# A change to a kernel

A Trainium2 kernel in raw Bass. Each change is traced through the code before it is run; then its result is given, and at the end why.

## The inputs

From the reference program:

~~~python
D_MODEL = 1024
BATCH = 1
SEQ = 512
DEPTH = 2
CTX_LEN = 256
GRID_W = 64
EPS = 1e-6
FOURIER_GROUPS = 4
FOURIER_GD = 64
FOURIER_W = FOURIER_GROUPS * FOURIER_GD
ATT_HEADS = 8
ATT_KV_HEADS = 2
ATT_GROUP = ATT_HEADS // ATT_KV_HEADS
HEAD_DIM = 64
ATT_W = ATT_HEADS * HEAD_DIM
ATT_KV_W = ATT_KV_HEADS * HEAD_DIM
HG_HEADS = 4
HG_DK = 64
HG_DV = 64
HG_W = HG_HEADS * HG_DK
MIX_W = FOURIER_W + ATT_W + HG_W
OFF_FOURIER = 0
OFF_Q = OFF_FOURIER + FOURIER_W
OFF_K = OFF_Q + ATT_W
OFF_V = OFF_K + ATT_KV_W
OFF_FF = OFF_V + ATT_KV_W
OFF_FB = OFF_FF + HG_W
OFF_I = OFF_FB + HG_W
OFF_HQ = OFF_I + HG_W
OFF_G = OFF_HQ + HG_W
PROJ_W = OFF_G + HG_W
D_FF = -(-8 * D_MODEL // (3 * 256)) * 256
ROPE_THETA = 10000.0
Q_BLOCK = 128
HG_CHUNK = 64
N_EVEN = (DEPTH + 1) // 2
N_ODD = DEPTH // 2
D_FF_2 = 2816
NORM_EPS = 1e-6
ATTN_HEADS = 8
ATTN_WIDTH = ATTN_HEADS * HEAD_DIM
ROT_DIM = HEAD_DIM // 4
ROPE_THETA_2 = 500000.0
MOBA_BLOCK = 256
MOBA_TOPK = 3
MOBA_Q_CHUNK = 32
def setup_inputs(seed=0):
    out = dict(first_inputs(seed))
    for name, value in second_inputs(seed + 1).items():
        if name != "x":
            out[name + "_2"] = value
    return out
def setup_inputs(seed=0):
    import zlib
    import numpy as np
    out = dict(_drawn_inputs(seed))
    spreads = {}
    factors = {'q_norm': 8.0,
     'k_norm': 8.0,
     'hg_norm': 4.688,
     'lru_gate_a_b_2': 39.458,
     'lru_gate_x_b_2': 8.0}
    for name, (base, spread) in spreads.items():
        noise = np.random.default_rng([zlib.crc32(name.encode()), seed]).standard_normal(out[name].shape)
        drawn = base * np.exp(spread * noise) if base else spread * noise
        out[name] = __import__('jax').numpy.asarray(drawn.astype(out[name].dtype))
    for name, factor in factors.items():
        out[name] = (out[name] * factor).astype(out[name].dtype)
    return out
~~~

## The kernel

This version passes the check below. Parts that the changes do not touch are left out, as marked.

~~~python
import numpy as np
import concourse.bass as bass
from concourse import mybir
F32 = mybir.dt.float32
F32R = mybir.dt.float32r
U8 = mybir.dt.uint8
ALU = mybir.AluOpType
ACT = mybir.ActivationFunctionType
AX_X = mybir.AxisListType.X
P = 128
D = 1024
NC = D // P
SEQ, CTX = 512, 256
TOK = SEQ + CTX
BANK = 512
DEPTH = 2
# ... lines 17 to 23 stand in the diff
SH_A, SC_A, G_A, SH_F, SC_F, G_F = (NC * j for j in range(6))
UF, UQ, UK, UV, UFF, UFB, UI, UHQ, UG, UN = 0, 2, 6, 7, 8, 10, 12, 14, 16, 18
# ... lines 26 to 31 left out
    at, n = {}, 0
# ... lines 33 to 37 left out
        at[name] = n
# ... lines 39 to 42 left out
    at, n = {}, 0
# ... lines 44 to 53 left out
def ffn_stages(name):
    return [s for g, nk in enumerate(GROUPS[name]) for s in ((f"{name}.up{g}", nk), (f"{name}.down{g}", 4))]
FIRST, N_PANELS = panel_starts()
FOUR = FIRST["ff1.down2"]
SEVENS = {FIRST[up] + i: (up, i) for up in SEVEN for i in range(GROUPS[up[:-4]][int(up[-1])])}
# ... lines 59 to 65 stand in the diff
    n = earlier_of(n)
    if n not in SEVENS:
        return "panel", n
    up, i = SEVENS[n]
# ... lines 70 to 76 left out
def split_steps():
    at, n, wide = {}, 1, wide_starts()
    for i in range(N_PANELS):
        at[i] = []
# ... lines 81 to 95 left out
    first = FIRST["out0"]
    at["mo"] += [n for n in at[first] if n == first + 2]
    at[first] = [n for n in at[first] if n != first + 2]
    for first in late_starts():
# ... lines 100 to 107 left out
PARTS = [slice(0, SEQ // 2), slice(SEQ // 2, SEQ), slice(0, SEQ)]
# ... lines 109 to 124 left out
        self.sem, self.by, self.n, self.at, self.final = sem, by, 0, {}, False
    def up(self, instruction, *keys):
        instruction.then_inc(self.sem, self.by)
        self.n += self.by
        for key in keys:
            self.at[key] = self.n
# ... lines 131 to 145 left out
def program(nc, xT, cvec, cols, panels, ada_panels, w_four, lru_gates, mats, rope1, rope2, dft_x, dft_c, masks,
# ... lines 147 to 149 left out
    block_summed = Signal(semaphore("block_summed"))
    matmul_done = Signal(semaphore("matmul_done"))
    panel_high = Signal(semaphore("panel_high"))
    panel_low = Signal(semaphore("panel_low"))
    scalar_wrote = Signal(semaphore("scalar_wrote"))
    vector_wrote = Signal(semaphore("vector_wrote"))
# ... lines 156 to 168 left out
    B, T, H, L, A, V, G = (block_summed, matmul_done, panel_high, panel_low, scalar_wrote, vector_wrote,
# ... lines 170 to 173 left out
    base = 4352
    class Shelf:
        def __init__(self, at):
            self.at = at
        def take(self, name, shape, dt=F32):
            t = nc.alloc_sbuf_tensor_at(name, shape, dt, offset=self.at)
            self.at += -(-int(np.prod(shape[1:])) * (1 if dt is U8 else 4) // 32) * 32
            assert self.at <= base + 219 * 1024 - 256, (name, self.at)
            return t
    keep = Shelf(base)
    X = keep.take("X", [P, NC, TOK])
# ... lines 185 to 193 stand in the diff
    stats = keep.at
# ... lines 195 to 204 stand in the diff
    RC = keep.take("RC", [P, TOK // P])
    cv = keep.take("cv", [P, NC, 32])
    HM = keep.take("HM", [P, 4])
    sh = keep.take("sh", [P, NC, 32])
# ... lines 209 to 211 left out
    first = -(-keep.at // 256) * 256
    shelf = Shelf(first)
    ring_start = [shelf.take(f"ada_start{s}", [P, NC, 2 * P]) for s in range(6)]
    mix1 = []
    for l in range(DEPTH):
        shelf = Shelf(first if l == 0 else base + 219 * 1024 - 256 - UN * TOK * 4)
        b = {"U": shelf.take(f"U_{l}", [P, UN, TOK])}
        top = shelf.at if l == 0 else first
        shelf = Shelf(top)
# ... lines 221 to 225 left out
        shelf = Shelf(top)
# ... lines 227 to 238 left out
        shelf = Shelf(loop)
# ... lines 240 to 252 left out
        shelf = Shelf(top)
# ... lines 254 to 264 left out
        shelf = Shelf(top)
# ... lines 266 to 272 left out
        shelf = Shelf(ad)
# ... lines 274 to 279 left out
    def seven_buffers(name, at, n, order, lower_left):
        shelf, half, b = Shelf(at), n // 2, {}
        for k in order:
            if k == "XL":
                XE = nc.alloc_sbuf_tensor_at(f"XE_{name}", [P, NC, n], F32, offset=shelf.at)
# ... lines 285 to 288 left out
        low, high, lo, hi = slice(0, NC // 2), slice(NC // 2, NC), slice(0, half), slice(half, n)
# ... lines 290 to 292 left out
            b["TE"][t] = nc.alloc_sbuf_tensor_at(f"{t}E_{name}", [P, NC // 2, half], F32, offset=shelf.at)[:]
            b["TL"][t] = shelf.take(f"{t}L_{name}", [P, NC // 2, half], F32R)[:]
        b["F"] = {t: nc.alloc_sbuf_tensor_at(f"F{t}_{name}", [P, NC // 2, half], F32, offset=o)
                  for t, o in zip(("11", "12", "22"), (shelf.at - 6 * 16 * half, shelf.at - 4 * 16 * half, shelf.at - 2 * 16 * half))}
        b["F"]["21"] = nc.alloc_sbuf_tensor_at(f"F21_{name}", [P, NC // 2, half], F32,
                                               offset=lower_left)
        for t, ks, ns in (("B11", low, lo), ("B12", low, hi), ("B21", high, lo), ("B22", high, hi), ("t4", low, hi)):
            b["TH"][t], b["TL"][t], b["TE"][t] = b["XH"][:, ks, ns], b["XL"][:, ks, ns], XE[:, ks, ns]
        return b
    ffn = {"ff0": seven_buffers("ff0", first, TOK, ("XH", "XL", "HH", "HL"),
                                first + (2 * NC + GROUPS["ff0"][0]) * 4 * TOK),
           "ff1": seven_buffers("ff1", first, SEQ, ("HH", "HL", "XH", "XL"), base + 219 * 1024 - 256 - 4 * 4 * PANEL)}
    shelf = Shelf(first)
    YS = [shelf.take(f"YS{s}", [P, SEQ]) for s in range(2)]
# ... lines 307 to 312 stand in the diff
            b = {"Y": shelf.take(f"Y_{name}", [P, NC, SEQ])}
# ... lines 314 to 319 stand in the diff
        U, V2 = low.take(f"U2_{l}", [P, 2 * NC, SEQ]), high.take(f"U2b_{l}", [P, more, SEQ])
        b = {"U": [U[:, c, :] for c in range(2 * NC)] + [V2[:, c, :] for c in range(more)]}
# ... lines 322 to 345 left out
    def emit(te, ac, ve, gp, sp):
# ... lines 347 to 358 left out
        def col(name, j=0, n=1):
            return C[:, j + COL[name]:j + COL[name] + n]
# ... lines 361 to 364 left out
        def sp_panels():
            for n in range(N_PANELS):
# ... lines 367 to 374 left out
                if n >= 2:
                    sp.wait_ge(*L[n - 2])
# ... lines 377 to 379 left out
        def sp_quarters(n):
# ... lines 381 to 384 left out
            sp.wait_ge(*V[(up, "a2", i)])
            load(0)
            sp.wait_ge(*V[(up, "a3 low", i)])
            load(3)
            sp.wait_ge(*V[(up, "A22 low", i)])
            load(2)
            sp.wait_ge(*L[n - 2])
# ... lines 392 to 410 left out
        def sp_hgrn_panels(l):
# ... lines 412 to 416 left out
            for q in range(2 * sum(HG_STEPS[l])):
                s, h = q % len(pieces), q % 2
                if q >= len(pieces):
                    sp.wait_ge(*T[(name, "half", q - len(pieces))])
# ... lines 421 to 429 left out
        def ve_split(n):
            s = slot_of(n)
            ve.wait_ge(*H[n])
            L.up(ve.tensor_tensor(WL[s].rearrange("p k n -> p (k n)"), raw[:, n % 2, :],
                                  WH[s].bitcast(F32).rearrange("p k n -> p (k n)"), ALU.subtract), n)
        def te_gemm(name, n, nk, XH, XL, ctx, ready, evac, beside=None, start=0):
            p0 = FIRST[name]
            for p in range(start, n):
                s = slot_of(p0 + p)
                te.wait_ge(*L[p0 + p])
                for j in range(2):
                    if beside:
                        beside(p, j)
                    m = 2 * p + j
                    wait_bank(j)
                    if ctx:
                        wait_bank(2 + j)
                    for k in range(nk):
                        if m == 0:
                            ready(k)
                        for q, (w, x) in enumerate(((WH, XH), (WH, XL), (WL, XH))):
                            st, end = k == 0 and q == 0, k == nk - 1 and q == 2
                            lhsT = w[s][:, k, j * P:(j + 1) * P]
                            t = te.matmul(PS[:, j, :], lhsT, x[:, k, 0:SEQ], start=st, stop=end)
                            if ctx:
                                t = te.matmul(PS[:, 2 + j, 0:CTX], lhsT, x[:, k, SEQ:TOK], start=st, stop=end)
                    B.up(t, (name, m))
                    if j == 1:
                        B.mark(("panel", p0 + p))
                    evac(m, j)
                if beside:
                    beside(p, 2)
        def te_first(name, XH, XL, ready, beside, evac):
            p0 = FIRST[name]
            for k in range(NC):
                beside(k)
                ready(k)
                for j in range(2):
                    if k == 0:
                        te.wait_ge(*L[p0])
# ... lines 470 to 480 left out
        def te_product(to, s, j, k, XH, XL, cols, last, first=0):
# ... lines 482 to 485 left out
        def te_wide(name, stage, n, XH, XL, evac, before, place, beside=None):
            p0 = FIRST[name]
            def opened(m):
                te.wait_ge(*L[p0 + m // 2])
# ... lines 490 to 527 left out
        def te_late(name, nk, XH, XL, ready, evac, before, begun=0, lead=2):
            p0 = FIRST[name]
            def products(m, h, ks):
                first = first_k(m)
                if ks[0] == first:
                    te.wait_ge(*L[p0 + m // 2])
# ... lines 534 to 583 left out
        def ac_gemm(name, n, evac, beside=None, taken=()):
            for p in range(n):
                if FIRST[name] + p not in ENTERED and p not in taken:
                    for q in SPLITS[FIRST[name] + p]:
                        ac_split(q)
                for j in range(2):
                    if beside:
                        beside(p, j)
                    evac(2 * p + j, j)
                if beside:
                    beside(p, 2)
        def ve_gemm(name, n, evac, beside=None, taken=()):
            for p in range(n):
                if FIRST[name] + p not in ENTERED and p not in taken:
                    for q in SPLITS[FIRST[name] + p]:
                        ve_split(q)
                for j in range(2):
                    if beside:
                        beside(p, j)
                    evac(2 * p + j, j)
                if beside:
                    beside(p, 2)
# ... lines 606 to 651 left out
        def ve_normed(name, XH, XL, ctx, gain, shift, ahead=None, after=None, kept=False):
# ... lines 653 to 682 left out
        def ac_normed(name, XH, ctx, shift, free=None, store=None):
# ... lines 684 to 763 left out
        def ac_enter1(name, run, XH, norm_ctx, shift, store=None):
# ... lines 765 to 772 left out
        def ve_enter1(name, run, XH, XL, norm_ctx, gain, shift, kept=False):
# ... lines 774 to 792 left out
        def gp_ada(name, into, signal, panel, back=None):
# ... lines 794 to 824 left out
        def ve_ada_bias(name, panel, m, n=2):
# ... lines 826 to 1034 left out
                        V.up(ve.tensor_copy(b["U"][:, 2 * at + m, SEQ:TOK], PS[:, 2 + j, 0:CTX]), (name, "c", m))
# ... lines 1036 to 1511 left out
                    V.up(ve.tensor_copy(b["U"][:, UF + m, a:a + n], src), (name, "u", a, m))
# ... lines 1513 to 1518 left out
            te_attend(name, b, attention1_tiles(l), lambda c, h, q0: b["U"][rows(h), UQ + c, q0:q0 + P],
                      lambda c, h, k0, n: b["KK"][(c // 2 + h) % 2][rows(h), k0:k0 + n],
                      lambda c, h, kt: b["VT"][:, kt, rows(c // 2)], None, AxialQueries(l),
                      MOD // 2 if l == 0 else None, opening=lambda: te_mixed(l))
# ... lines 1523 to 1527 left out
            ve_attend(name, b, attention1_tiles(l), lambda c, q0: b["U"][:, UQ + c, q0:q0 + P], None,
                      score_scale(l, 1), AxialQueries(l), None, MOD // 2 if l == 0 else None, lambda: ve_mixed_out(l))
# ... lines 1530 to 1889 left out
                        V.up(ve.tensor_copy(S[:, 1], new), (name, "S", d))
# ... lines 1891 to 1939 left out
        def ve_square_sum(name, key, u, n, first=False):
# ... lines 1941 to 1943 left out
            V.up(ve.tensor_tensor(SS[:, 0:n], SS[:, 0:n], SQ[u][:, 0:n], ALU.add), (name, "SS"), key + ("added",))
# ... lines 1945 to 1954 left out
        def te_out1(l):
            b, name, ctx = mix1[l], f"wo{l}", l == 0
            N = TOK if ctx else SEQ
            def products(m, k):
                s, to, cut = slot_of(FIRST[name] + m // 2), out_bank(l, m), slice(m % 2 * P, (m % 2 + 1) * P)
                if k == 0:
                    te.wait_ge(*L[FIRST[name] + m // 2])
# ... lines 1962 to 2017 left out
        def ve_out1(l):
# ... lines 2019 to 2026 left out
            if l:
                for q in SPLITS[FIRST[name] + 1]:
# ... lines 2029 to 2035 stand in the diff
            def store(c):
                k = c % (NC // 2)
                low, high = (b["F"][f"{c // (NC // 2) + 1}{j}"] for j in (1, 2))
                pieces = [(0, half, 0, low[:, k, :]), (half, SEQ, 0, high[:, k, 0:SEQ - half])]
# ... lines 2040 to 2045 left out
        def ve_token_sum(name, b, t):
            F, E = b["F"], b["TE"]
# ... lines 2048 to 2054 stand in the diff
                ve.wait_ge(*B[(f"{name}.up0", 2 * GROUPS[name][0] - 1)])
            V.up(ve.tensor_tensor(E[t], a[:], c[:], op), (name, t, "sum"))
        def ac_tokens(name, b, t):
            ac.wait_ge(*V[(name, "t2" if t == "t1" else t, "sum")])
            A.up(ac.activation(b["TH"][t], b["TE"][t], ACT.Copy), (name, t, "H"))
        def ve_tokens(name, b, t):
# ... lines 2061 to 2066 stand in the diff
            def product(f, i):
# ... lines 2068 to 2074 stand in the diff
                B.up(mm, (up, f, i))
            def rows_two(i):
                te.wait_ge(*V[(up, "A22 low", i)])
                te.wait_ge(*V[(up, "C22", i)])
                te.wait_ge(*V[(name, "t4", "L")])
                product("Q4", i)
                bank(6 + i % 2, V, up, "C21", i)
            def first_row(i):
                te.wait_ge(*L[p0 + i])
                te.wait_ge(*A[(up, "s2", i)])
                product("P3", i)
# ... lines 2086 to 2091 stand in the diff
                product("P1", i)
                wait_bank(i % 2)
# ... lines 2094 to 2097 left out
                te.wait_ge(*V[(up, "a2 low", i)])
                te.wait_ge(*A[(up, "s0", i)])
# ... lines 2100 to 2102 left out
                for f in ("P5", "P7") if i else ("P7", "P5"):
                    if f == "P5":
                        te.wait_ge(*V[(up, "a1 low", i)])
                        te.wait_ge(*A[(up, "s1", i)])
                    else:
                        te.wait_ge(*V[(up, "a3 low", i)])
                        wait_bank(6 + i % 2)
                    product(f, i)
# ... lines 2111 to 2125 stand in the diff
                if i == 0:
                    ac.wait_ge(*B[freed_by(p0 + 1)])
# ... lines 2128 to 2134 stand in the diff
                A.up(ac.activation(b["s0"], PS[:, 4 + i % 2, 0:half], ACT.Copy), (up, "s0", i))
# ... lines 2136 to 2142 stand in the diff
                    ac_seven_ahead(up, i + 1)
                ac.wait_ge(*B[(up, "P6", i)])
                if i >= 2:
                    ac.wait_ge(*V[(up, "C21", i - 2)])
# ... lines 2147 to 2158 stand in the diff
                if i:
                    ac.wait_ge(*V[(up, "C22", i - 1)])
                A.up(ac.activation(b["s2"], PS[:, 4 + i % 2, 0:half], ACT.Copy, scale=-1.0), (up, "s2", i))
                if i + 1 < n:
                    ac_seven_a2(up, i + 1)
            ac_split(p0 + n)
            ac_seven_gate(up, n - 1, b, half, N)
            ac_seven_hidden(up, n - 1, b)
        def ac_seven_gate(up, i, b, half, N):
            ac.wait_ge(*B[(up, "P3", i)])
            A.up(ac.activation(b["G"][i % 2][:, half:N], PS[:, 4 + i % 2, 0:half], ACT.Silu), (up, "silu high", i))
        def ac_seven_hidden(up, i, b):
# ... lines 2171 to 2206 stand in the diff
                if i:
                    ve.wait_ge(*V[(up, "hidden", i - 1)])
                V.up(ve.tensor_tensor(U[:, half:N], PS[:, 6 + i % 2, 0:half], b["s2"], ALU.add), (up, "C22", i))
            def lower_left(i):
                ve.wait_ge(*B[(up, "Q4", i)])
                ve.wait_ge(*A[(up, "s1", i)])
                V.up(ve.tensor_tensor(U[:, 0:half], PS[:, 6 + i % 2, 0:half], b["s1"][i % 2], ALU.add), (up, "C21", i))
# ... lines 2214 to 2216 left out
                V.up(ve.tensor_tensor(b["G"][i % 2], b["G"][i % 2], U[:, 0:N], ALU.mult), (up, "hidden", i))
            def hidden_low(i):
                ve.wait_ge(*A[(up, "HH", i)])
# ... lines 2220 to 2226 stand in the diff
                if i >= 2:
                    ve.wait_ge(*V[(up, "HL", i - 2)])
                V.up(ve.tensor_tensor(b["G"][i % 2][:, 0:half], PS[:, i % 2, 0:half], b["s0"], ALU.add), (up, "C11", i))
# ... lines 2230 to 2255 left out
        def te_ffn1(l):
            name, ctx, n = f"ff{l}", l == 0, TOK if l == 0 else SEQ
            b = ffn[name]
            for g, nk in enumerate(GROUPS[name]):
                up, down = f"{name}.up{g}", f"{name}.down{g}"
                def evac_up(m, to):
# ... lines 2262 to 2266 left out
                def evac_down(m, j):
# ... lines 2268 to 2281 left out
        def ac_ffn1(l):
# ... lines 2283 to 2287 left out
            for g, nk in enumerate(GROUPS[name]):
                up, down = f"{name}.up{g}", f"{name}.down{g}"
                def evac_up(m, j):
                    c = m // 2
                    if j == 0:
# ... lines 2293 to 2296 left out
                        elif g:
                            ac.wait_ge(*V[(f"{name}.up{g - 1}", "HL", GROUPS[name][g - 1] - 1)])
                        for a, e, q in spans(ctx):
                            src = b["GA"][:, a:e] if raw else PS[:, bank_of(g, m) + 2 * q, 0:e - a]
# ... lines 2301 to 2305 left out
                def evac_down(m, j):
                    if g == len(GROUPS[name]) - 1:
                        ac.wait_ge(*V[(down, "x", m)])
                        if m >= 2:
                            ac.wait_ge(*V[(down, "square", m - 2, "added")])
                        A.up(ac.activation(SQ[j][:, 0:n], X[:, m, 0:n], ACT.Square), (down, "square", m))
                        ac_raw("wi1", mix1[1]["XH"], m, True, gain_of(1, SC_A))
                def beside_down(p, j):
                    later = f"{name}.up{g + 1}"
                    if j == 0 and later in SEVEN:
                        if g == 0 and p < 3:
                            ac_tokens(name, b, ("t1", "t3", "t2")[p])
                        if p == 3:
                            ac_seven_ahead(later, 0)
                            ac_seven_a2(later, 0)
# ... lines 2321 to 2328 left out
        def ve_ffn1(l):
# ... lines 2330 to 2333 left out
            for g, nk in enumerate(GROUPS[name]):
                up, down = f"{name}.up{g}", f"{name}.down{g}"
# ... lines 2336 to 2339 left out
                def evac_up(m, j):
# ... lines 2341 to 2352 left out
                                t = ve.scalar_tensor_tensor(b["GA"][:, a:e], SQ[0][:, a:e], shb[:, 2 + q:3 + q],
                                                            b["GA"][:, a:e], ALU.add, ALU.mult)
                            else:
                                t = ve.tensor_tensor(b["GA"][:, a:e], PS[:, bank_of(g, m) + 2 * q, 0:e - a],
                                                     b["GA"][:, a:e], ALU.mult)
# ... lines 2358 to 2361 left out
                def beside_down(p, j):
                    later = f"{name}.up{g + 1}"
                    if j == 0 and later in SEVEN:
                        if g == 0 and p == 2:
                            ve_token_sum(name, b, "t4")
                        if g == 0 and p < 3:
                            ve_tokens(name, b, ("t1", "t3", "t2")[p])
                        if p == 3:
                            ve_seven_sums(later, 0)
                            ve_seven_ahead(later, 0)
                            ve_seven_more(later, 0)
                            ve_seven_a2(later, 0)
                def evac_down(m, j):
# ... lines 2375 to 2378 left out
                def beside_up(p, j):
                    if (p, j) in ((2, 2), (3, 1)):
                        for t in ("t1",) if p == 2 else ("t3", "t2"):
                            ve_token_sum(name, b, t)
# ... lines 2383 to 2390 left out
        def ac_last_result(m, h):
            ac.wait_ge(*V[("ff1.down2", "x", m, h)])
            ac_half_square("fin", m, h, X[:, m, :])
        def ve_last_result(m, h):
            cols, down = PARTS[h], "ff1.down2"
            ve.wait_ge(*B[(down, m, h)])
            V.up(ve.scalar_tensor_tensor(X[:, m, cols], PS[:, late_bank(m, h), cols], mod[:, 1, m + G_F, 0:1],
                                         X[:, m, cols], ALU.mult, ALU.add), (down, "x", m, h))
        RN = YS[0]
# ... lines 2400 to 2425 left out
        def ac_boundary(before, producer, result, stage, high, store=None):
# ... lines 2427 to 2474 left out
        def ve_boundary(before, producer, result, stage, low, start, x):
# ... lines 2476 to 2525 left out
            if late:
# ... lines 2527 to 2530 left out
                ve.wait_ge(*A[(stage, "RS")])
        def ac_high(stage, XH, g):
            def high(c, h):
                cols = PARTS[h]
# ... lines 2535 to 2537 left out
        def ve_low(stage, XH, XL, g):
            def low(c, h):
                cols = PARTS[h]
                ve.wait_ge(*A[(stage, "XH", c, h)])
                V.up(ve.scalar_tensor_tensor(XL[:, c, cols], X[:, c, cols], col("pre", g * NC + c),
                                             XH[:, c, cols].bitcast(F32), ALU.mult, ALU.subtract), (stage, "XL", c, h))
            return low
        def ve_final(name):
            def x(c, h):
                cols = PARTS[h]
# ... lines 2548 to 2550 left out
        def ve_post(name, before, g, src):
            def start(c, h):
                cols = PARTS[h]
# ... lines 2554 to 2558 left out
            def x(c, h):
                cols = PARTS[h]
# ... lines 2561 to 2563 left out
        def ac_down_result(name):
            def result(m, h):
                ac.wait_ge(*V[(f"{name}.down2", "x", m, h)])
                ac_half_square(f"{name}.y", m, h, ffn[name]["Y"][:, m, :])
            return result
        def ve_down_result(name):
            def result(m, h):
                Y, cols, down = ffn[name]["Y"], PARTS[h], f"{name}.down2"
                ve.wait_ge(*B[(down, m, h)])
# ... lines 2573 to 2577 left out
        def te_ffn2(name, before):
            b = ffn[name]
            for g, nk in enumerate(GROUPS[name]):
                up, down = f"{name}.up{g}", f"{name}.down{g}"
                def evac_up(m, to):
                    bank(to, V, up, "gated" if m % 2 == 0 else "up" if g == 0 and m < 4 else "hidden", m // 2)
                def evac_down(m, to):
                    bank(to, V, down, "x", m)
                def evac_late(m, h, to):
                    bank(to, V, down, "x", m, h)
# ... lines 2588 to 2594 stand in the diff
                else:
                    te_late(down, nk, whole(b["HH"]), whole(b["HL"]), ready, evac_late, f"{name}.y")
        def ac_ffn2(name):
            b, gate = ffn[name], gates_of(name)
            for g, nk in enumerate(GROUPS[name]):
                up, down = f"{name}.up{g}", f"{name}.down{g}"
# ... lines 2601 to 2606 left out
                def evac_up(m, j):
                    if g or m >= 4:
                        (high if j else silu)(m // 2)
                    elif m == 0:
# ... lines 2611 to 2619 stand in the diff
            for g, nk in enumerate(GROUPS[name]):
                up, down = f"{name}.up{g}", f"{name}.down{g}"
                def gated(c):
# ... lines 2623 to 2625 left out
                    elif g:
                        ve.wait_ge(*V[(f"{name}.up{g - 1}", "HL", GROUPS[name][g - 1] - 1)])
                    V.up(ve.tensor_tensor(gate(c), PS[:, place(2 * c) if g == 0 else 0, :], RN[:], ALU.mult),
                         (up, "gated", c))
                def low(c):
                    ve.wait_ge(*A[(up, "HH", c)])
                    V.up(ve.tensor_tensor(b["HL"][:, c, :], gate(c), b["HH"][:, c, :].bitcast(F32), ALU.subtract),
                         (up, "HL", c))
# ... lines 2634 to 2638 left out
                        V.up(ve.tensor_tensor(SQ[c][:, 0:SEQ], PS[:, place(2 * c + 1), :], RN[:], ALU.mult), (up, "up", c))
# ... lines 2640 to 2645 left out
                def evac_up(m, j):
# ... lines 2647 to 2662 left out
                def evac_down(m, j):
                    ve.wait_ge(*B[(down, m)])
                    if g == 0:
# ... lines 2666 to 2674 stand in the diff
            return lambda c: ffn[name]["Y"][:, c, :]
        def chunk_of(l, m):
            return m if l else (m + 12) % 20
        def gp_in2():
            b = mix2[0]
            gp.wait_ge(*B[("panel", FIRST["a0.down2"] + 3)])
# ... lines 2681 to 2706 left out
                V.up(ve.tensor_tensor(b["U"][chunk_of(l, m)], PS[:, (place if l else place_two)(m), :], RN[:],
                                      ALU.mult), (name, "u", m))
# ... lines 2709 to 2801 left out
        def ve_beside_in(m):
# ... lines 2803 to 2810 left out
            if 6 <= m < 10:
                c = m - 6
                x, src = b["lru_x"][:, c, :], b["U"][c + 12]
# ... lines 2814 to 2853 left out
                V.up(ve.tensor_tensor(b["U"][c + 12], b["lru_r"][:, c, :], b["U"][c + 16], ALU.mult),
                     ("lru", c, "out"))
# ... lines 2856 to 2863 left out
                G.up(gp.tensor_tensor(SQ[0][:, 0:SEQ], b["U"][i], b["tab"][:, 0, :], ALU.mult))
                gp.wait_ge(*G.now())
                gp.wait_ge(*V[("mo", "sin", i)])
                G.up(gp.tensor_tensor(b["U"][i], (SQ[1], SS)[i % 2][:, 0:SEQ], SQ[0][:, 0:SEQ], ALU.add),
                     ("mo", "rotated", i))
# ... lines 2869 to 2876 left out
        def te_begin_out(g, s):
# ... lines 2878 to 2882 left out
            if pair == 0 and m == 0:
                te.wait_ge(*V[("out0", "XL", k)])
            if k == 0:
                te.wait_ge(*L[p0 + pair])
# ... lines 2887 to 2894 left out
        def ac_begin_out(pair):
            for m in (2 * pair, 2 * pair + 1):
                ac.wait_ge(*T[("out0", "begun", m)])
# ... lines 2898 to 2912 left out
        def ve_half2(k):
            b = mix2[0]
            ve.wait_ge(*A[("out0", "XH", k)])
# ... lines 2916 to 2966 left out
                    V.up(ve.tensor_tensor(mix2[0]["U"][result_chunk(0, m)][:, cols], PS[:, late_bank(m, h), cols],
                                          begun(m)[:, cols], ALU.add), (name, "x", m, h))
# ... lines 2969 to 3130 left out
        base = h * HD
        for first, w in pairs:
# ... lines 3133 to 3162 left out
    a2 = (pos.astype(f)[:, None] * inv).T
# ... lines 3164 to 3191 left out
    low, high = w[:, :, :NC // 2], w[:, :, NC // 2:]
# ... lines 3193 to 3196 left out
    out, at = [], 0
    for g, nk in enumerate(GROUPS[name]):
# ... lines 3199 to 3209 left out
    cols = np.concatenate([
        chunks(a["b_ada"]), two(a["q_norm"]).T, two(a["k_norm"]).T, two(a["hg_norm"]).T, chunks(a["hg_lb_logits"]),
        chunks(a["final_norm"]), chunks(a["norm_pre_2"]), chunks(a["norm_post_2"]), chunks(a["lru_conv_w_2"][0]),
        chunks(a["lru_conv_b_2"][0]), chunks(a["lru_gate_a_b_2"].reshape(-1)),
        chunks(a["lru_gate_x_b_2"].reshape(-1)), chunks(a["lru_lambda_2"][0]), chunks(a["c_conv_w_2"][0]),
    ], 1)
# ... lines 3216 to 3250 left out
~~~

## The check

Each version is built for the chip and then run in the instruction-level simulator with its race detector on. The run must end, and the outputs must be finite and agree with the reference within bounds. A version can fail by a data race, a semaphore race, a deadlock, NaN or inf, wrong values, a read of memory that it has not written, or a refusal by the build. The simulator fills memory that was never written with NaN and refuses most reads of bytes that still belong to an earlier tile.

## Change 1, to the kernel above

~~~diff
--- before.py
+++ after.py
@@ -17,7 +17,8 @@
 HD = 64
 DFF = 2816
 GROUPS = {f"{s}{l}": [8, 8, 6] for s in ("ff", "a", "b") for l in range(2)} | {"ff0": [4, 6, 6, 6]}
-SEVEN = {f"ff0.up{g}" for g in (1, 2, 3)} | {f"ff1.up{g}" for g in (1, 2)}
+SECOND = [f"{s}{l}" for l in range(DEPTH) for s in ("a", "b")]
+SEVEN = {f"ff0.up{g}" for g in (1, 2, 3)} | {f"{name}.up{g}" for name in ["ff1"] + SECOND for g in (1, 2)}
 PANEL = NC * 2 * P
 EPS = 1e-6
 MOD = 6 * NC
@@ -59,7 +60,12 @@
 def slot_of(n):
     if n < FOUR or FIRST["in0"] + 4 <= n < FIRST["out0"]:
         return n % 2
-    return (n - FIRST["in0"]) % 4 if n < FIRST["out0"] else (n - FIRST["out0"]) % 4
+    base = FIRST["in0"] if n < FIRST["out0"] else FIRST["out0"]
+    for name in SECOND:
+        first = FIRST[f"{name}.up0"]
+        if first + 4 <= n < FIRST[f"{name}.down2"]:
+            return (2 if (first - base) % 4 == 0 else 0) + (n - first) % 2
+    return (n - base) % 4
 def earlier_of(n):
     return max((q for q in range(n) if slot_of(q) == slot_of(n)), default=None)
 def freed_by(n):
@@ -185,9 +191,10 @@
     raw = keep.take("raw", [P, 2, PANEL])
     WH = [keep.take(f"WH{s}", [P, NC, 2 * P], F32R) for s in range(2)]
     WL = [keep.take(f"WL{s}", [P, NC, 2 * P], F32R) for s in range(2)]
-    SH = nc.alloc_sbuf_tensor_at("SH", [P, 8, BANK], F32R, offset=keep.at - 4 * 4 * PANEL)
-    SL = nc.alloc_sbuf_tensor_at("SL", [P, 8, BANK], F32R, offset=keep.at - 2 * 4 * PANEL)
-    SE = nc.alloc_sbuf_tensor_at("SE", [P, 8, BANK], F32, offset=keep.at - 2 * 4 * PANEL)
+    slots_at = [keep.at - 4 * 4 * PANEL, base + 219 * 1024 - 256 - 4 * 4 * PANEL]
+    SH, SL = ([nc.alloc_sbuf_tensor_at(f"{k}{i}", [P, 8, BANK], F32R, offset=at + o) for i, at in enumerate(slots_at)]
+              for k, o in (("SH", 0), ("SL", 2 * 4 * PANEL)))
+    SE = [nc.alloc_sbuf_tensor_at(f"SE{i}", [P, 8, BANK], F32, offset=at + 2 * 4 * PANEL) for i, at in enumerate(slots_at)]
     C = keep.take("C", [P, NCOL])
     M = keep.take("M", [P, mats.shape[1], P])
     mod = keep.take("mod", [P, DEPTH, MOD, 2])
@@ -195,10 +202,9 @@
     SQ = [keep.take(f"SQ{s}", [P, TOK]) for s in range(2)]
     SS = keep.take("SS", [P, TOK])
     RS = keep.take("RS", [P, TOK])
-    for s in (2, 3):
-        top = Shelf(base + 219 * 1024 - 256 - (4 - s) * 2 * 4 * PANEL)
-        WH.append(top.take(f"WH{s}", [P, NC, 2 * P], F32R))
-        WL.append(top.take(f"WL{s}", [P, NC, 2 * P], F32R))
+    top = Shelf(slots_at[1])
+    for W, k in ((WH, "WH"), (WL, "WL")):
+        W.extend(top.take(f"{k}{s}", [P, NC, 2 * P], F32R) for s in (2, 3))
     eps = keep.take("eps", [P, 1])
     one = keep.take("one", [P, 1])
     spare = keep.take("spare", [P, 1])
@@ -307,6 +313,8 @@
     second = shelf.at
     tile = 4 * NC * SEQ
     mix2 = []
+    def b_at(start, n):
+        return start + n * tile
     for l in range(DEPTH):
         for name in (f"a{l}", f"b{l}"):
             shelf = Shelf(second)
@@ -314,6 +322,21 @@
             for k in ("HH", "XH", "XL", "HL"):
                 b[k] = shelf.take(f"{k}_{name}", [P, NC, SEQ], F32R)
             b["GA"] = shelf.take(f"GA_{name}", [P, SEQ])
+            half = SEQ // 2
+            b |= {"G": [b["GA"][:], RS[:, 0:SEQ]], "U": SS, "s0": SQ[0][:, 0:half], "s2": SQ[0][:, half:SEQ],
+                  "s1": [SQ[1][:, 0:half], SQ[1][:, half:SEQ]]}
+            XE = nc.alloc_sbuf_tensor_at(f"XE_{name}", [P, NC, SEQ], F32, offset=b_at(second, 3))
+            shelf = Shelf(slots_at[1 - slot_of(FIRST[f"{name}.up1"]) // 2])
+            b["F"], b["TH"], b["TL"], b["TE"] = {}, {}, {}, {}
+            for t, f in (("t1", "11"), ("t2", "12"), ("t3", "22")):
+                b["F"][f] = nc.alloc_sbuf_tensor_at(f"F{f}_{name}", [P, NC // 2, half], F32, offset=shelf.at)
+                b["TH"][t] = shelf.take(f"{t}H_{name}", [P, NC // 2, half], F32R)[:]
+                b["TE"][t] = nc.alloc_sbuf_tensor_at(f"{t}E_{name}", [P, NC // 2, half], F32, offset=shelf.at)[:]
+                b["TL"][t] = shelf.take(f"{t}L_{name}", [P, NC // 2, half], F32R)[:]
+            b["F"]["21"] = shelf.take(f"F21_{name}", [P, NC // 2, half])
+            lower, upper, lo, hi = slice(0, NC // 2), slice(NC // 2, NC), slice(0, half), slice(half, SEQ)
+            for t, ks, ns in (("B11", lower, lo), ("B21", upper, lo), ("B22", upper, hi), ("t4", lower, hi)):
+                b["TH"][t], b["TL"][t], b["TE"][t] = b["XH"][:, ks, ns], b["XL"][:, ks, ns], XE[:, ks, ns]
             ffn[name] = b
         more = (4, 8)[l]
         low, high = Shelf(second), Shelf(second + 4 * tile)
@@ -2029,7 +2052,10 @@
                     ve_split(q)
             ve_gemm(name, 4, evac, None, (0, 1) if l else ())
         def op(up, q):
-            return q if slot_of(FIRST[up] - 1) == 0 else (q + 4) % 8
+            return q if slot_of(FIRST[up] - 1) % 2 == 0 else (q + 4) % 8
+        def planes(up):
+            k = slot_of(FIRST[up]) // 2
+            return SH[k], SL[k], SE[k]
         def quarter(n, q, width=1):
             return raw[:, n % 2, q * BANK:(q + width) * BANK]
         def ac_kept(name, b, half, shift):
@@ -2048,7 +2074,7 @@
             a, c, op = {"t1": (F["11"], F["12"], ALU.subtract), "t3": (F["12"], F["22"], ALU.subtract),
                         "t2": (E["t3"], F["11"], ALU.subtract), "t4": (E["t2"], F["21"], ALU.add)}[t]
             if t == "t1":
-                ve.wait_ge(*A[(name, "F", NC - 1)])
+                ve.wait_ge(*(V if name in SECOND else A)[(name, "F", NC - 1)])
             if t == "t2":
                 ve.wait_ge(*V[(name, "t3", "sum")])
             if t == "t4":
@@ -2061,6 +2087,7 @@
             ve.wait_ge(*A[(name, t, "H")])
             V.up(ve.tensor_tensor(b["TL"][t], b["TE"][t], b["TH"][t].bitcast(F32), ALU.subtract), (name, t, "L"))
         def te_seven(up, n, b, half):
+            SH_, SL_, _ = planes(up)
             p0, name = FIRST[up], up[:-4]
             banks = {"P1": lambda i: 4 + i % 2, "P2": lambda i: i % 2, "P7": lambda i: 6 + i % 2}
             banks |= {"P6": banks["P1"], "P5": banks["P1"], "P3": banks["P1"], "Q4": banks["P7"]}
@@ -2068,7 +2095,7 @@
                 q, t = FACTORS[f]
                 first = f in ("P1", "P2", "P7")
                 for k in range(NC // 2):
-                    for r, (w, x) in enumerate(((SH, "TH"), (SH, "TL"), (SL, "TH"))):
+                    for r, (w, x) in enumerate(((SH_, "TH"), (SH_, "TL"), (SL_, "TH"))):
                         mm = te.matmul(PS[:, banks[f](i), 0:half], w[:, op(up, q), k * P:(k + 1) * P], b[x][t][:, k, :],
                                        start=first and k == 0 and r == 0, stop=k == NC // 2 - 1 and r == 2,
                                        skip_group_check=not first)
@@ -2086,6 +2113,9 @@
                 bank(4 + i % 2, A, up, "silu high", i)
             for t in ("t1", "t2", "t3"):
                 te.wait_ge(*V[(name, t, "L")])
+            if name in SECOND:
+                for t in ("B11", "B21", "B22"):
+                    te.wait_ge(*V[(name, t, "L")])
             for i in range(n):
                 te.wait_ge(*V[(up, "A1 low", i)])
                 wait_bank(4 + i % 2)
@@ -2111,15 +2141,18 @@
             first_row(n - 1)
             rows_two(n - 1)
         def ac_seven_ahead(up, i):
+            SH_, _, _ = planes(up)
             n = FIRST[up] + i
             ac.wait_ge(*panel_landed[n % 2][n])
             ac.wait_ge(*B[(up, "P2", i - 1) if i else freed_by(n)])
-            A.up(ac.activation(SH[:, op(up, 4):op(up, 4) + 2, :].rearrange("p q n -> p (q n)"), quarter(n, 0, 2), ACT.Copy),
+            A.up(ac.activation(SH_[:, op(up, 4):op(up, 4) + 2, :].rearrange("p q n -> p (q n)"), quarter(n, 0, 2), ACT.Copy),
                  (up, "A1 high", i))
         def ac_seven_a2(up, i):
+            SH_, _, SE_ = planes(up)
             ac.wait_ge(*V[(up, "a4", i)])
-            A.up(ac.activation(SH[:, op(up, 6), :], SE[:, op(up, 6), :], ACT.Copy), (up, "a2 high", i))
+            A.up(ac.activation(SH_[:, op(up, 6), :], SE_[:, op(up, 6), :], ACT.Copy), (up, "a2 high", i))
         def ac_seven(up, n, b, half, N):
+            SH_, _, SE_ = planes(up)
             p0 = FIRST[up]
             for i in range(n):
                 G_ = b["G"][i % 2]
@@ -2128,7 +2161,7 @@
                 else:
                     ac.wait_ge(*B[(up, "P5", i - 1)])
                 ac.wait_ge(*V[(up, "a1", i)])
-                A.up(ac.activation(SH[:, op(up, 1), :], SE[:, op(up, 7), :], ACT.Copy), (up, "a1 high", i))
+                A.up(ac.activation(SH_[:, op(up, 1), :], SE_[:, op(up, 7), :], ACT.Copy), (up, "a1 high", i))
                 ac.wait_ge(*B[(up, "P1", i)])
                 if i:
                     ac.wait_ge(*V[(up, "C11", i - 1)])
@@ -2136,7 +2169,7 @@
                 if i:
                     ac.wait_ge(*B[(up, "P7", i - 1)])
                 ac.wait_ge(*V[(up, "a3", i)])
-                A.up(ac.activation(SH[:, op(up, 0), :], quarter(p0 + i, 3), ACT.Copy), (up, "a3 high", i))
+                A.up(ac.activation(SH_[:, op(up, 0), :], quarter(p0 + i, 3), ACT.Copy), (up, "a3 high", i))
                 ac.wait_ge(*V[(up, "C11", i)])
                 A.up(ac.activation(G_[:, 0:half], G_[:, 0:half], ACT.Silu), (up, "silu low", i))
                 if i + 1 < n:
@@ -2147,12 +2180,12 @@
                 A.up(ac.activation(b["s1"][i % 2], PS[:, 4 + i % 2, 0:half], ACT.Copy, scale=-1.0), (up, "s1", i))
                 if i:
                     ac.wait_ge(*B[(up, "Q4", i - 1)])
-                A.up(ac.activation(SH[:, op(up, 2), :], quarter(p0 + i, 2), ACT.Copy), (up, "A22 high", i))
+                A.up(ac.activation(SH_[:, op(up, 2), :], quarter(p0 + i, 2), ACT.Copy), (up, "A22 high", i))
                 if i:
                     ac_seven_gate(up, i - 1, b, half, N)
                 elif up[-1] == "1":
                     ac_tokens(up[:-4], b, "t4")
-                A.up(ac.activation(SH[:, op(up, 3), :], quarter(p0 + i, 1), ACT.Copy), (up, "a4 high", i))
+                A.up(ac.activation(SH_[:, op(up, 3), :], quarter(p0 + i, 1), ACT.Copy), (up, "a4 high", i))
                 if i:
                     ac_seven_hidden(up, i - 1, b)
                 ac.wait_ge(*B[(up, "P5", i)])
@@ -2171,36 +2204,41 @@
             ac.wait_ge(*V[(up, "hidden", i)])
             A.up(ac.activation(b["HH"][:, i, :], b["G"][i % 2], ACT.Copy), (up, "HH", i))
         def ve_seven_sums(up, i):
+            _, _, SE_ = planes(up)
             n = FIRST[up] + i
             ve.wait_ge(*panel_landed[n % 2][n])
             if i == 0:
                 ve.wait_ge(*B[freed_by(n)])
             else:
                 ve.wait_ge(*V[(up, "a1 low", i - 1)])
-            V.up(ve.tensor_tensor(SE[:, op(up, 7), :], quarter(n, 3), quarter(n, 2), ALU.add), (up, "a1", i))
+            V.up(ve.tensor_tensor(SE_[:, op(up, 7), :], quarter(n, 3), quarter(n, 2), ALU.add), (up, "a1", i))
             ve.wait_ge(*V[(up, "a1", i)])
             V.up(ve.tensor_tensor(quarter(n, 3), quarter(n, 3), quarter(n, 0), ALU.add), (up, "a3", i))
         def ve_seven_ahead(up, i):
+            SH_, SL_, _ = planes(up)
             n = FIRST[up] + i
             ve.wait_ge(*A[(up, "A1 high", i)])
-            V.up(ve.tensor_tensor(SL[:, op(up, 4):op(up, 4) + 2, :].rearrange("p q n -> p (q n)"), quarter(n, 0, 2),
-                                  SH[:, op(up, 4):op(up, 4) + 2, :].rearrange("p q n -> p (q n)").bitcast(F32), ALU.subtract),
+            V.up(ve.tensor_tensor(SL_[:, op(up, 4):op(up, 4) + 2, :].rearrange("p q n -> p (q n)"), quarter(n, 0, 2),
+                                  SH_[:, op(up, 4):op(up, 4) + 2, :].rearrange("p q n -> p (q n)").bitcast(F32), ALU.subtract),
                  (up, "A1 low", i))
         def ve_seven_more(up, i):
+            _, _, SE_ = planes(up)
             n = FIRST[up] + i
             if i:
                 ve.wait_ge(*B[(up, "P6", i - 1)])
-            V.up(ve.tensor_tensor(SE[:, op(up, 6), :], SE[:, op(up, 7), :], quarter(n, 0), ALU.add), (up, "a2", i))
+            V.up(ve.tensor_tensor(SE_[:, op(up, 6), :], SE_[:, op(up, 7), :], quarter(n, 0), ALU.add), (up, "a2", i))
             ve.wait_ge(*V[(up, "a2", i)])
-            V.up(ve.tensor_tensor(quarter(n, 1), quarter(n, 1), SE[:, op(up, 6), :], ALU.add), (up, "a4", i))
+            V.up(ve.tensor_tensor(quarter(n, 1), quarter(n, 1), SE_[:, op(up, 6), :], ALU.add), (up, "a4", i))
         def ve_seven_a2(up, i):
+            SH_, SL_, SE_ = planes(up)
             ve.wait_ge(*A[(up, "a2 high", i)])
-            V.up(ve.tensor_tensor(SL[:, op(up, 6), :], SE[:, op(up, 6), :], SH[:, op(up, 6), :].bitcast(F32), ALU.subtract), (up, "a2 low", i))
+            V.up(ve.tensor_tensor(SL_[:, op(up, 6), :], SE_[:, op(up, 6), :], SH_[:, op(up, 6), :].bitcast(F32), ALU.subtract), (up, "a2 low", i))
         def ve_seven(up, n, b, half, N):
+            SH_, SL_, SE_ = planes(up)
             p0, U = FIRST[up], b["U"]
             def low(f, q, src, i):
                 ve.wait_ge(*A[(up, f"{f} high", i)])
-                return ve.tensor_tensor(SL[:, op(up, q), :], src, SH[:, op(up, q), :].bitcast(F32), ALU.subtract)
+                return ve.tensor_tensor(SL_[:, op(up, q), :], src, SH_[:, op(up, q), :].bitcast(F32), ALU.subtract)
             def lower_right(i):
                 ve.wait_ge(*B[(up, "P7", i)])
                 ve.wait_ge(*A[(up, "s2", i)])
@@ -2220,7 +2258,7 @@
                 V.up(ve.tensor_tensor(b["HL"][:, i, :], b["G"][i % 2], b["HH"][:, i, :].bitcast(F32), ALU.subtract),
                      (up, "HL", i))
             for i in range(n):
-                V.up(low("a1", 1, SE[:, op(up, 7), :], i), (up, "a1 low", i))
+                V.up(low("a1", 1, SE_[:, op(up, 7), :], i), (up, "a1 low", i))
                 V.up(low("a3", 0, quarter(p0 + i, 3), i), (up, "a3 low", i))
                 ve.wait_ge(*B[(up, "P2", i)])
                 ve.wait_ge(*A[(up, "s0", i)])
@@ -2588,7 +2626,7 @@
                 if g == 0:
                     te_wide(up, name, nk, whole(b["XH"]), whole(b["XL"]), evac_up, before, place)
                 else:
-                    te_gemm(up, nk, NC, b["XH"], b["XL"], False, lambda k: None, evac_up)
+                    te_seven(up, nk, b, SEQ // 2)
                 ready = lambda k: te.wait_ge(*V[(up, "HL", k)])
                 if g < len(GROUPS[name]) - 1:
                     te_gemm(down, 4, nk, b["HH"], b["HL"], False, ready, evac_down)
@@ -2611,9 +2649,43 @@
                         for step in (silu, high):
                             for c in range(2):
                                 step(c)
-                ac_gemm(up, nk, evac_up)
+                def beside_down(p, j):
+                    if j:
+                        return
+                    if g == 0 and p == 0:
+                        ac.wait_ge(*B[(f"{name}.up0", 2 * GROUPS[name][0] - 1)])
+                        for t in ("B11", "B21", "B22"):
+                            ac_entered_half(name, b, t)
+                    if g == 0 and p == 1:
+                        ac.wait_ge(*V[(name, "B11", "L")])
+                        ac_tokens(name, b, "t1")
+                    if g == 0 and p == 2:
+                        ac.wait_ge(*V[(name, "B22", "L")])
+                        ac_tokens(name, b, "t3")
+                        ac_tokens(name, b, "t2")
+                    if p == 3:
+                        ac_seven_ahead(f"{name}.up{g + 1}", 0)
+                        ac_seven_a2(f"{name}.up{g + 1}", 0)
+                if g:
+                    ac_seven(up, nk, b, SEQ // 2, SEQ)
+                else:
+                    ac_gemm(up, nk, evac_up)
                 if g < len(GROUPS[name]) - 1:
-                    ac_gemm(down, 4, lambda m, j: None)
+                    ac_gemm(down, 4, lambda m, j: None, beside_down)
+        def ac_entered_half(name, b, t):
+            ac.wait_ge(*V[(name, "F", NC - 1)])
+            A.up(ac.activation(b["TH"][t], b["F"][t[1:]][:], ACT.Copy), (name, t, "H"))
+        def ve_entered_half(name, b, t):
+            ve.wait_ge(*A[(name, t, "H")])
+            V.up(ve.tensor_tensor(b["TL"][t], b["F"][t[1:]][:], b["TH"][t].bitcast(F32), ALU.subtract), (name, t, "L"))
+        def ve_entered(name, b, g3, c):
+            if c == 0:
+                ve.wait_ge(*B[("panel", FIRST[f"{name}.up0"] + 1)])
+            for h in range(2):
+                cols = PARTS[h]
+                t = ve.scalar_tensor_tensor(b["F"][f"{c // (NC // 2) + 1}{h + 1}"][:, c % (NC // 2), :], X[:, c, cols],
+                                            col("pre", g3 * NC + c), RN[:, cols], ALU.mult, ALU.mult)
+            V.up(t, (name, "F", c))
         def ve_ffn2(name, g3):
             b, Y, gate = ffn[name], ffn[name]["Y"], gates_of(name)
             ve_halve(g3)
@@ -2666,9 +2738,38 @@
                         V.up(ve.tensor_copy(Y[:, m, :], PS[:, j, :]), (down, "x", m))
                     else:
                         V.up(ve.tensor_tensor(Y[:, m, :], PS[:, j, :], Y[:, m, :], ALU.add), (down, "x", m))
-                ve_gemm(up, nk, evac_up)
+                def beside_up(p, j):
+                    if j == 0 and 4 <= p < 6:
+                        for c in range(4 * (p - 4), 4 * (p - 4) + 4):
+                            ve_entered(name, b, g3, c)
+                    if j == 0 and p == 6:
+                        ve_token_sum(name, b, "t1")
+                        ve_token_sum(name, b, "t3")
+                        ve_token_sum(name, b, "t2")
+                def beside_down(p, j):
+                    if j:
+                        return
+                    if g == 0 and p == 0:
+                        for t in ("B11", "B21", "B22"):
+                            ve_entered_half(name, b, t)
+                    if g == 0 and p == 1:
+                        ve_tokens(name, b, "t1")
+                    if g == 0 and p == 2:
+                        ve_tokens(name, b, "t3")
+                        ve_tokens(name, b, "t2")
+                        ve_token_sum(name, b, "t4")
+                    if p == 3:
+                        later = f"{name}.up{g + 1}"
+                        ve_seven_sums(later, 0)
+                        ve_seven_ahead(later, 0)
+                        ve_seven_more(later, 0)
+                        ve_seven_a2(later, 0)
+                if g:
+                    ve_seven(up, nk, b, SEQ // 2, SEQ)
+                else:
+                    ve_gemm(up, nk, evac_up, beside_up)
                 if g < len(GROUPS[name]) - 1:
-                    ve_gemm(down, 4, evac_down)
+                    ve_gemm(down, 4, evac_down, beside_down)
         def gates_of(name):
             return lambda c: RS[:, 0:SEQ] if c % 2 else ffn[name]["GA"][:]
         def ffn_result(name):
~~~

### Trace

1. The diff in order, without judgement.
- `SECOND`, `SEVEN`: up1 and up2 of a0, b0, a1, b1 become seven-product stages.
- `slot_of`: panels `first+4` to `down2-1` of those stages use two of the four slots.
- `slots_at`, `SH`, `SL`, `SE`: one set of planes per slot pair. `WH`/`WL` 2 and 3 become WH2, WH3, WL2, WL3.
- `ffn[name]` of SECOND: adds `G`, `U`, `s0`, `s1`, `s2`, `F`, `TH`, `TL`, `TE`.
- `op`, `planes`, and the seven helpers: index the planes by slot pair.
- `ve_token_sum`: "t1" waits on V for SECOND.
- `te_seven`: SECOND waits for B11, B21, B22 low parts.
- `te_ffn2`, `ac_ffn2`, `ve_ffn2`: groups 1 and 2 call the seven routines, and new `beside_up`/`beside_down` prepare operands.
- `ac_entered_half`, `ve_entered_half`, `ve_entered`: new.

2. Slots. A SECOND stage has 8+4+8+4+6+4 = 34 panels. `gp_in2` waits on a0.down2's last panel, which puts a0 before in0. With a0.up0 at in0-34, -34 % 4 = 2, so up0 panels 0 to 3 take slots 2, 3, 0, 1 and the two-slot range uses 0, 1, 0, 1. With b0.up0 at out0+4 the remainder is 0, so its first four are 0, 1, 2, 3 and the rest use 2, 3. up1 starts at first+12, an even offset, so `slot_of(FIRST[up]) // 2` is 0 for a0 and 1 for b0. `down2` begins at remainder (2+30) % 4 = 0 for a0 and 30 % 4 = 2 for b0. This is consistent.

3. Plane layout. PANEL = 8*2*128 = 2048. One WH slot is 8*256*4 = 8192 B. `SH` is 8*512*4 = 16384 B, equal to two WH slots, and the SL offset is 2*4*PANEL = 16384. The top shelf now takes WH2, WH3, then WL2, WL3, matching `SH1`/`SL1`. `SE` lies on `SL`, as before. This closes.

4. New operand buffers. Each [P, 4, 256] fp32 is 4096 B. Three H/L pairs plus `F21` give 7*4096 = 28672 B, inside the 32768 B of the other slot pair. The aliases matter. `F11`, `F12`, `F22` are allocated at `shelf.at` before `t1H`, `t2H`, `t3H` are taken, so they share those bytes. Likewise `b["TE"][t] = nc.alloc_sbuf_tensor_at(f"{t}E_{name}", ..., offset=shelf.at)` precedes `b["TL"][t] = shelf.take(f"{t}L_{name}", ...)`, so `TE["t2"]` and `TL["t2"]` are the same bytes.

5. Can `ve_entered` overwrite weights in use? The first call waits for `B[("panel", FIRST[f"{name}.up0"] + 1)]`. The pair that holds F was used only by up0 panels 0 and 1 within that range. The two writes of an iteration cover h = 0 and 1, and `t` of the second signals ("F", c). `ve_token_sum` "t1" waits for ("F", 7). Closed by those waits.

6. Does the scalar write to `TH["t1"]` (over F11) destroy a value still wanted? Readers of F11 are the t1 sum, the t2 sum, `ac_entered_half` B11 and `ve_entered_half` B11. `ac_tokens` "t1" waits for the t2 sum, which follows the t1 sum on VectorE, and the line before it waits for ("B11", "L"). F22 under t3H is protected by ("B22", "L") and the t3 sum. F12 under t2H is read by the t1 and t3 sums, both issued before the awaited t2 sum. Closed.

7. `B11`, `B21`, `B22` and `t4` write over XH/XL quarters. `ac_entered_half` is preceded by a wait on the last up0 product, and VectorE's low parts wait for the scalar high parts. `XE` at `b_at(second, 3)` is the fourth tile, after Y, HH, XH: that is XL. Closed.

8. The t4 sum. In the new VectorE `beside_down` at g = 0, p = 2 the order is:
`ve_tokens(name, b, "t3")`
`ve_tokens(name, b, "t2")`
`ve_token_sum(name, b, "t4")`.
`ve_tokens` "t2" waits for A ("t2", "H") and issues `V.up(ve.tensor_tensor(b["TL"][t], b["TE"][t], b["TH"][t].bitcast(F32), ALU.subtract), (name, t, "L"))`. By step 4 it writes the residual over `TE["t2"]`.
Then "t4" is `(E["t2"], F["21"], ALU.add)`, so it reads those bytes.
Question: is the intended E["t2"] still there, or is the read ordered after the write?
The old `ve_ffn1` `beside_down` answers the first half by contrast: at p == 2 it calls `ve_token_sum(name, b, "t4")` before `ve_tokens` of "t2". Here the order is reversed, so t2's value is already replaced by its rounding residual.

9. The wait between them. The t4 branch waits for `B[(f"{name}.up0", 2 * GROUPS[name][0] - 1)]`, the last up0 product. That TensorE signal precedes the token work and says nothing about V ("t2", "L"). The "t2" branch's wait on the t3 sum does not run for t4. No other line stands between the two VectorE instructions. So a VectorE write of 4096 B per partition is followed directly by a VectorE read of the same bytes with no semaphore wait. The Trainium skill's Vector engine page states that the drain between VectorE instructions does not make a same-engine read-after-write safe, and that the tail of the preceding output is read stale. The kernel itself waits at such places: `ve.wait_ge(*V[(up, "a2", i)])` before a4 reads a2, and `ve.wait_ge(*V[(name, "t3", "sum")])` before the t2 sum. This is an unordered access pair on every run of a0 group 0, the earliest SECOND stage.

10. What would follow if the race passed unnoticed. t4 would be close to F21 alone instead of t2 + F21. `ac_tokens` "t4" runs in `ac_seven` at i = 0 of up1, TH["t4"] and TL["t4"] take it, and `product("Q4", i)` feeds C21. The lower-left results would be finite and wrong by about a whole activation block.

11. Remaining places. The seven stages in SECOND use G = GA and RS[0:512], U = SS, s0/s2 = halves of SQ0, s1 = halves of SQ1: fp32 SBUF, legal for ScalarE and VectorE. `raw` quarters follow the panel parity n % 2 and `op` now takes `slot_of(...) % 2`, giving the same values 0 and 1. The t operands are read by up2 too, while `down2` panels 2 and 3 later land on that pair. Their split's position is in left-out lines, so it is not judged. `banks` still gives 4+i%2, i%2, 6+i%2.

12. A wait cycle? ScalarE at p = 2 waits for the t3 and t2 sums, issued in up0 at p = 6. VectorE at p = 2 then waits for t3 H and t2 H, both issued by ScalarE there. The scalar t4 copy comes later and waits for the t4 sum. No cycle appears.

13. Weighing. The slot remapping and the buffers hold. The certain fault is the t4 sum placed after the t2 residual: it is first met as an unordered VectorE write and read of `t2L`/`t2E` in a0, during down0 panel 2, before any output can be compared. The wrong t4 value is the second consequence and would show if same-engine order were accepted. The forecast is a data race, with wrong values as the alternative.

Verdict before the run: it fails with a data race (chance of passing: 3 in 100).

### Result

The version failed with a data race.

~~~text
RaceCondition: Single-core race (core 0)
READ(t2E_a0_285) without proper synchronization with prior op WRITE(t2L_a0_286) which is DVE instruction #1707, but this READ is only synchronized with DVE instructions through #1700.
Prior Instruction I-36306 : DVE TensorTensor wait:S[scalar_wrote]>=962 out=[dt.float32r@t2L_a0_286_set:[[1024, 128], [1, 1024]]] in=[dt.float32@t2E_a0_285_set:[[1024, 128], [1, 1024]], dt.float32@t2H_a0_284_set:[[1024, 128], [1, 1024]]] op=AluOpType.subtract  update:S[vector_wrote]++1
Current Instruction I-36308 : DVE TensorTensor wait:S[block_summed]>=376 out=[dt.float32@XE_a0_278_set+256:[[4096, 128], [512, 4], [1, 256]]] in=[dt.float32@t2E_a0_285_set:[[1024, 128], [1, 1024]], dt.float32@F21_a0_291_set:[[1024, 128], [1, 1024]]] op=AluOpType.add  update:S[vector_wrote]++1
~~~

## Trying a fix

Steps 8 and 9 found this fault: the message's WRITE of `t2L_a0_286` is DVE instruction #1707, I-36306, and the READ of `t2E_a0_285` is the t4 sum, I-36308, synchronized only through #1700. The sum must read before the residual is written; a wait would preserve wrong values.

~~~diff
--- before.py
+++ after.py
@@ -2757,6 +2757,6 @@
                     if g == 0 and p == 2:
                         ve_tokens(name, b, "t3")
+                        ve_token_sum(name, b, "t4")
                         ve_tokens(name, b, "t2")
-                        ve_token_sum(name, b, "t4")
                     if p == 3:
                         later = f"{name}.up{g + 1}"
~~~

The sum now reads `TE["t2"]` before its residual replaces it, as in `ve_ffn1`. The t2 sum is already ordered: `ve_tokens` of t1 waits for a scalar copy that waited for it. No bytes or increments are added, and no wait cycle appears. The remaining risk is a hidden fault in later stages, chiefly the splits of `down2` panels 2 and 3 over the t operands, whose places rest on left-out lines. Chance of passing: 66 in 100.

The patched version passed the check.

The pass confirms that the order of the t4 sum and the t2 residual was the fault in simulation; the patched version was not run on a chip. The patch cures it, because the sum reads `TE["t2"]` while it still holds t2. It adds no wait and gives up no part of the change. The shared `beside_down` mends all of a0, b0, a1 and b1.

## Why change 1 failed

The rule that decides the case: a buffer shared by a sum and its residual must have every reader of the sum before the residual is written, and a VectorE read-after-write needs a wait or an explicit drain that covers the write. The second half rests on the Vector engine page, on the DRAIN.

Before the change, groups 1 and 2 of a0, b0, a1 and b1 ran `te_gemm` and formed no token sums.

A chip would be harmed (not run): the sum is overwritten before it is needed.

The trace in hindsight. The forecast was right. Steps 4, 8 and 9 decided it. Step 9 is false in "with no semaphore wait": the read does wait, on `block_summed`, as the same step had said; what is missing is a wait, direct or through another engine, that covers the write. Step 2's "b0.up0 at out0+4" and the place of a0 just before in0 rest on left-out lines, and a1 and b1 were not traced there. Step 11 left the split of `down2` open; the patched version's pass shows no fault there in simulation.

To carry over. When a residual is written over its own source, check that every other reader of that source is ordered before the residual's write, and that each reader has a wait, direct or through another engine, or, on the writer's own engine, a wait or an explicit drain, that covers the write of the source.
